# A change to a kernel

A Trainium2 kernel in raw Bass. Each change is traced through the code before it is run; then its result is given, and at the end why.

## The inputs

From the reference program:

~~~python
D_MODEL = 1024
BATCH = 1
SEQ = 256
DEPTH = 1
CHUNK = 64
CONV_CH = D_MODEL
CONV_K = 31
D_INNER = 2 * D_MODEL
HEAD_DIM = 64
N_HEADS = D_INNER // HEAD_DIM
N_GROUPS = 8
HEADS_PER_GROUP = N_HEADS // N_GROUPS
D_STATE = 128
SSM_CONV_K = 4
XBC_CH = D_INNER + 2 * N_GROUPS * D_STATE
FFN_HIDDEN = ((8 * D_MODEL // 3 + 255) // 256) * 256
RMS_EPS = 1e-6
LN_EPS = 1e-5
OFF_Z = 2 * CONV_CH
OFF_XBC = OFF_Z + D_INNER
OFF_DT = OFF_XBC + XBC_CH
OFF_GATE = OFF_DT + N_HEADS
IN_COLS = OFF_GATE + 2 * D_MODEL
LRU_HEADS = 16
LRU_HEAD_DIM = 64
D_LRU = LRU_HEADS * LRU_HEAD_DIM
SC_GROUPS = 8
SC_GROUP_DIM = 64
D_SC = SC_GROUPS * SC_GROUP_DIM
D_MIX = D_LRU + D_SC
D_IN = 2 * D_LRU + 3 * D_SC
LRU_CONV_WIDTH = 4
SC_CONV_WIDTH = 3
RG_C = 8.0
D_FF = 3 * D_MODEL
FFN_CONV_WIDTH = 3
EPS = 1e-6
_drawn_inputs = setup_inputs
def setup_inputs(seed=0):
    out = dict(first_inputs(seed))
    for name, value in second_inputs(seed + 1).items():
        if name != "x":
            out[name + "_2"] = value
    return out
def setup_inputs(seed=0):
    import zlib
    import numpy as np
    out = dict(_drawn_inputs(seed))
    spreads = {}
    factors = {'gate_b': 8.0,
     'glu_b': 4.783,
     'conv_ln_b': 5.726,
     'conv_pw_b': 3.452,
     'ssm_conv_b': 2.689,
     'norm1_g_2': 5.926,
     'lru_conv_b_2': 27.568,
     'lru_ba_2': 64.0,
     'lru_bx_2': 64.0,
     'norm2_g_2': 46.376,
     'final_g_2': 7.493}
    for name, (base, spread) in spreads.items():
        noise = np.random.default_rng([zlib.crc32(name.encode()), seed]).standard_normal(out[name].shape)
        drawn = base * np.exp(spread * noise) if base else spread * noise
        out[name] = jnp.asarray(drawn.astype(out[name].dtype))
    for name, factor in factors.items():
        out[name] = (out[name] * factor).astype(out[name].dtype)
    return out
~~~

## The kernel

This version passes the check below. Parts that the changes do not touch are left out, as marked.

~~~python
from contextlib import ExitStack
import numpy as np
import concourse.bass as bass
from concourse import mybir
F32 = mybir.dt.float32
F32R = mybir.dt.float32r
ALU = mybir.AluOpType
ACT = mybir.ActivationFunctionType
P = 128
T = 256
D = 1024
KD = D // P
TT = T // P
PIECE = 8 * P
RING = 8
# ... lines 16 to 18 left out
PAD = CONV_K - 1
# ... lines 20 to 25 left out
FFN = 2816
KF = FFN // P
D_LRU = 1024
D_SC = 512
KSC = D_SC // P
LRU_K = 4
SC_K = 3
# ... lines 33 to 35 left out
RMS_EPS = 1e-6
# ... lines 37 to 52 left out
LRUX0 = DOWN1 + KF
SC0 = LRUX0 + KD
LRUG0 = SC0 + 3 * KSC
# ... lines 56 to 98 left out
def split_order(p, turn=0):
    return sum(q not in NATIVE for q in range(p)) + 1 + (6 if p < GATES0 else 8) * turn
STAGED_FFN1 = KD
class Count:
    def __init__(self, sem):
        self.sem, self.n, self.turn = sem, 0, None
    def value(self):
        return self.n if self.turn is None else self.n + self.per * self.turn
    def up(self, instruction):
        instruction.then_inc(self.sem, 1)
        self.n += 1
        return self.value()
# ... lines 111 to 115 left out
def hybrid_kernel(nc, x_in, weights, params_in, w_dt, lru_w, consts, out):
    cs_dram = nc.dram_tensor("cs_dram", [HEADS + HPG, T], F32).ap()
    stack = ExitStack()
    with stack:
        def sb(name, shape, dt=F32, scope=stack):
            return scope.enter_context(nc.sbuf_tensor(name, shape, dt))
        def sem(name):
            return stack.enter_context(nc.semaphore(name))
# ... lines 124 to 127 left out
        h_hi = sb("h_hi", [P, KD, T], F32R)
        h_lo = sb("h_lo", [P, KD, T], F32R)
# ... lines 130 to 132 left out
        zero = sb("zero", [P, P], F32R)
        mean = sb("mean", [P, T])
        sq_sum = sb("sq_sum", [P, 2, T])
        moment = sb("moment", [P, TT])
        scale = sb("scale", [P, TT])
        stage = sb("stage", [P, 2, T])
        stage2 = sb("stage2", [P, 2, T])
        sp = sb("sp", [P, 8, KD])
        ident = cst[:, 0:P]
        ones = cst[:, P:2 * P]
# ... lines 143 to 149 left out
        sq_wide = sb("sq_wide", [P, KD, PAD + T])
# ... lines 151 to 158 left out
        xdt = sb("xdt", [P, TT, HPG, HD], scope=s3)
# ... lines 160 to 175 left out
        ig = sb("ig", [P, KD, T], scope=s5)
        a_t = sb("a_t", [P, KD, T], scope=s5)
        th = sb("th", [P, KD, T], scope=s5)
        bd = sb("bd", [P, KD, 2, P], scope=s5)
        sc = sb("sc", [P, KSC, T], scope=s5)
        lru = sb("lru", [P, KD, T], scope=s5)
        sc_sum = sb("sc_sum", [P, T], scope=s5)
        u2 = sb("u2", [P, 2, LRU_K - 1 + T], scope=s5)
        s5.close()
        xp, rg = sq_wide, m_wide
        def staging(k):
            return (stage if k % 4 < 2 else stage2)[:, k % 2, :]
        rs, rs2 = mean[:, :], sq_sum[:, 1, :]
        A = [stack.enter_context(nc.psum_tensor(f"A{i}", [P, 512], F32)) for i in range(4)]
# ... lines 190 to 196 stand in the diff
            return DOWN1 + 2 * KD + (DOWN1_REST * (m | 1) + DOWN1_REST - 1) // 8 + 1
        def out2_done(m):
            return OUT2 + KSC + (m | 1) + 1
        def splits_before(m, done, first, end):
# ... lines 201 to 210 stand in the diff
        hi_ready, lo_ready, pieces_done = sem("hi_ready"), sem("lo_ready"), sem("pieces_done")
        constants_written = sem("constants_written")
        squares_ready, sums_ready, squares_summed = sem("squares_ready"), sem("sums_ready"), sem("squares_summed")
        mean_ready, scale_ready, rstd_ready = sem("mean_ready"), sem("scale_ready"), sem("rstd_ready")
        staged, stage_hi, operand_ready = sem("staged"), sem("stage_hi"), sem("operand_ready")
        act_steps, dve_steps, pool_steps = sem("act_steps"), sem("dve_steps"), sem("pool_steps")
        dt_raw_ready, dt_raw_used, cs_ready, tok_psum, scale_read = (
            sem("dt_raw_ready"), sem("dt_raw_used"), sem("cs_ready"), sem("tok_psum"), sem("scale_read"))
        gates_ready, rs_ready, rs2_ready, scaled = sem("gates_ready"), sem("rs_ready"), sem("rs2_ready"), sem("scaled")
        dt_abs, dt_exp = sem("dt_abs"), sem("dt_exp")
        cs_stored, csrow_loaded = sem("cs_stored"), sem("csrow_loaded")
        gate_ready, pairs_drained, drained = sem("gate_ready"), sem("pairs_drained"), sem("drained")
        conv_ready, silu_ready = sem("conv_ready"), sem("silu_ready")
        cb_ready, cb_used, xt_ready, xdt_ready = sem("cb_ready"), sem("cb_used"), sem("xt_ready"), sem("xdt_ready")
        dec_ready, m_ready, y_ready, yz_ready = sem("dec_ready"), sem("m_ready"), sem("y_ready"), sem("yz_ready")
        ysq_ready, first_tap = sem("ysq_ready"), sem("first_tap")
        conv_operand_ready, mixed_ready = sem("conv_operand_ready"), sem("mixed_ready")
        m_copied = sem("m_copied")
        conv_sum_ready, centred, conv_norm, mix_drained = (
            sem("conv_sum_ready"), sem("centred"), sem("conv_norm"), sem("mix_drained"))
        x_new, lru_w_loaded, c_ready, sp_exp = sem("x_new"), sem("lru_w_loaded"), sem("c_ready"), sem("sp_exp")
        copied, xp_ready, bd_ready, bd_drained, a_ready, m2_ready, mult_ready, gelu_ready = (
            sem("copied"), sem("xp_ready"), sem("bd_ready"), sem("bd_drained"), sem("a_ready"), sem("m2_ready"),
# ... lines 234 to 239 stand in the diff
        def dcol(name, c):
            return par[:, bass.ds(c + AT[name], 1)]
        block = stack.enter_context(nc.Block())
        @block.sync
        def _(sp_):
            for half_x in range(2):
                ks = slice(half_x * KD // 2, (half_x + 1) * KD // 2)
                sp_.dma_start(x[:, ks, :], x_in[:, ks, :]).then_inc(x_loaded[half_x], 16)
            sp_.dma_start(par[:, :], params_in).then_inc(const_loaded, 16)
            sp_.dma_start(cst[:, :], consts).then_inc(const_loaded, 16)
            for p, src in enumerate(stream_order()):
                s = p % RING
                if p >= RING:
                    if p - RING in NATIVE:
                        sp_.wait_ge(pieces_done, p - RING + 1)
                    else:
                        sp_.wait_ge(lo_ready, split_order(p - RING))
# ... lines 257 to 264 left out
        def _(pool):
            nc.gpsimd.memset(half[:, :], -0.5).then_inc(constants_written, 1)
            nc.gpsimd.memset(zero[:, :].bitcast(F32), 0.0).then_inc(constants_written, 1)
# ... lines 268 to 270 left out
            def rsqrt(n):
                pool.wait_ge(mean_ready, n)
                nc.gpsimd.tensor_tensor(scale[:, :], moment[:, :], half[:, :], ALU.pow).then_inc(scale_ready, 1)
# ... lines 274 to 276 left out
        def _(pe):
            mm = nc.tensor.matmul
            def tile(slot, j, hi, lo, dst, first, last, free=False):
                wh = w_hi[:, slot, j * P:(j + 1) * P]
                wl = w_lo[:, slot, j * P:(j + 1) * P]
                mm(dst, wh, lo, start=first, stop=False, skip_group_check=free)
                mm(dst, wh, hi, start=False, stop=False, skip_group_check=free)
                return mm(dst, wl, hi, start=False, stop=last, skip_group_check=free)
            def native_loaded(p, turn=0):
                pe.wait_ge(loaded[p % RING], 16 * (p // RING + 1) + 16 * turn)
            def native_piece(p, dst, operand, ready=None):
                native_loaded(p)
                for k in range(KD):
                    if ready is not None:
                        pe.wait_ge(ready, k + 1)
                    ins = mm(dst, raw[:, p % RING, k * P:(k + 1) * P], operand[:, k, :], start=k == 0, stop=k == KD - 1)
                ins.then_inc(pieces_done, 1)
            def chunk_piece(p, turn, dst, hi, lo, operand=None):
                pe.wait_ge(lo_ready, split_order(p, turn))
                for k in range(KD):
                    if operand is not None:
                        pe.wait_ge(operand_ready, operand + k + 1)
                    ins = tile(p % RING, k, hi[:, k, :], lo[:, k, :], dst, k == 0, k == KD - 1)
                ins.then_inc(pieces_done, 1)
            def clear_accumulators():
                for b in range(4):
                    mm(B[:, b, :], zero[:, :], zero[:, :].unsqueeze(1).to_broadcast([P, 4, P]), start=True,
                       stop=False, skip_group_check=True)
            def first_two(p, operand):
                pe.wait_ge(lo_ready, split_order(p + 1))
                for k in range(KD):
                    pe.wait_ge(operand_ready, operand + k + 1)
                    for j in range(2):
# ... lines 310 to 322 stand in the diff
                stay_clocked(bank, 3)
                spread_scale(norm_n, norm_bank)
                stay_clocked(bank, after)
            def scaled_four(p, operand, summed_n, norm_n, banks, norm_bank):
                pe.wait_ge(lo_ready, split_order(p + 3))
                for k in range(KD):
                    pe.wait_ge(operand_ready, operand + k + 1)
                    for j in range(4):
                        ins = tile((p + j) % RING, k, h_hi[:, k, :], h_lo[:, k, :], banks[j], k == 0, k == KD - 1)
                        if k == KD - 1:
                            ins.then_inc(pieces_done, 1)
                chunk_piece(p + 4, 0, banks[4], h_hi, h_lo)
                summed_squares(summed_n, norm_bank)
                pe.wait_ge(lo_ready, split_order(p + 5))
                for k in range(KD):
# ... lines 338 to 361 stand in the diff
                for t in range(TT):
                    ins = mm(bank[:, t:t + 1], sq_sum[:, 0, t * P:(t + 1) * P], ones[:, 0:1], start=True, stop=True)
                ins.then_inc(sums_ready, 1)
            def spread_scale(n, bank=A[3]):
                pe.wait_ge(scale_ready, n)
                for t in range(TT):
                    ins = mm(bank[:, T + t * P:T + (t + 1) * P], scale[:, t:t + 1].to_broadcast([P, P]), ident, start=True,
                             stop=True)
                ins.then_inc(rstd_ready, 1)
            def stay_clocked(bank, n):
                for _ in range(n):
                    mm(bank, zero[:, :], zero[:, :].unsqueeze(1).to_broadcast([P, 4, P]), start=True, stop=True,
                       skip_group_check=True)
            pe.wait_ge(constants_written, 4)
            stay_clocked(A[2][:, :], 14)
            pe.wait_ge(const_loaded, 32)
            summed_squares(1)
            stay_clocked(A[2][:, :], 1)
            spread_scale(1)
            def first_native(p):
                native_loaded(p)
                native_loaded(p + 1)
                for k in range(KD):
                    pe.wait_ge(staged, k + 1)
                    for j in range(2):
                        ins = mm(A[j][:, 0:T], raw[:, p + j, k * P:(k + 1) * P], hf[:, k, :], start=k == 0,
                                 stop=k == KD - 1)
                        if k == KD - 1:
                            ins.then_inc(pieces_done, 1)
            first_native(GLU0)
            for c in range(KD):
                for j in range(2 if c else 0):
                    if c >= 2:
                        pe.wait_ge(pairs_drained, c - 1)
                    p, dst = GLU0 + 2 * c + j, A[2 * (c % 2) + j][:, 0:T]
# ... lines 397 to 428 left out
            def cb(g):
# ... lines 430 to 432 left out
                mm(A[3][:, T:T + P], gb[:, 0, P:T], gb[:, 1, P:T], start=True, stop=True).then_inc(cb_ready, 1)
# ... lines 434 to 449 left out
            def y_sums(g):
# ... lines 451 to 455 left out
                ins.then_inc(sums_ready, 1)
            def y_scale(g):
                spread_scale(g + 2)
            def out_piece(p, turn, g, c):
                native_loaded(p, turn)
                pe.wait_ge(scale_read, g + 2)
                for m in range(KD):
                    ins = mm(acc_out(m), raw[:, p % RING, m * P:(m + 1) * P], yn[:, c, :], start=False, stop=False,
                             skip_group_check=True)
                ins.then_inc(pieces_done, 1)
# ... lines 466 to 481 left out
            for s in range(2 * KD - EARLY):
# ... lines 483 to 487 left out
                if s == 9:
# ... lines 489 to 492 left out
                    ins.then_inc(sums_ready, 1)
# ... lines 494 to 517 left out
            for n in (6, 7):
                chunk_piece(UP1 + n, 0, UP1_BANKS[n], h_hi, h_lo)
# ... lines 520 to 524 left out
            for j in range(UP1_TURNS * 4, KF):
                up_pair(UP1, j, 0, staged, STAGED_FFN1 + j - 1)
            def down_turns(p, turns, operand):
                with pe.Fori(0, turns) as i:
                    for m in range(KD):
                        pe.wait_ge(lo_ready, split_order(p + m, i))
                        if m == 0:
                            pe.wait_ge(operand_ready, i * 8 + (operand + 8))
                        for k in range(8):
                            ins = tile((p + m) % RING, k, hid_hi[:, bass.ds(i * 8 + k, 1), :].rearrange("p a t -> p (a t)"),
                                       hid_lo[:, bass.ds(i * 8 + k, 1), :].rearrange("p a t -> p (a t)"),
                                       acc_out(m), False, False, True)
                        ins.then_inc(pieces_done, 1)
# ... lines 538 to 540 left out
            for n in range(DOWN1_REST * KD):
                p = DOWN1 + 2 * KD + n // 8
                m, k = n // DOWN1_REST, n % DOWN1_REST
                if n % 8 == 0:
                    pe.wait_ge(lo_ready, split_order(p))
                if m == 0:
                    pe.wait_ge(operand_ready, done1 + 2 * KD + k + 1)
                ins = tile(p % RING, n % 8, hid_hi[:, 2 * KD + k, :], hid_lo[:, 2 * KD + k, :], acc_out(m),
                           False, False, True)
                if n % 8 == 7:
                    ins.then_inc(pieces_done, 1)
            spread_residual(5, 13, A[2][:, :])
            ops = done1 + KF
            def block_gates(c):
# ... lines 555 to 580 stand in the diff
                p = OUT2 + n // 8
                m, k = n // KSC, n % KSC
                if n % 8 == 0:
                    native_loaded(p)
                if m == 0:
                    pe.wait_ge(sc_ready, k + 1)
                ins = mm(acc_out(m), raw[:, p % RING, n % 8 * P:(n % 8 + 1) * P], sc[:, k, :], start=False, stop=False,
                         skip_group_check=True)
                if n % 8 == 7:
                    ins.then_inc(pieces_done, 1)
            for m in range(KD):
                p = OUT2 + KSC + m
                native_loaded(p)
                for k in range(KD):
                    if m == 0:
                        pe.wait_ge(lru_ready, k + 1)
                    ins = mm(acc_out(m), raw[:, p % RING, k * P:(k + 1) * P], lru[:, k, :], start=False, stop=False,
                             skip_group_check=True)
                ins.then_inc(pieces_done, 1)
            spread_residual(6, 15, A[2][:, :], 5)
            first_two(UP2, ops)
            up_pair(UP2, 1, 0)
            for j in range(2, 4):
                up_pair(UP2, j, 0, pairs_drained, KD + j - 1)
            with pe.Fori(1, UP2_TURNS) as i:
                for j in range(4):
                    up_pair(UP2, j, i, pairs_drained, i * 4 + (KD + j - 1))
            clear_accumulators()
            down_turns(DOWN2, KF2 // 8, ops + KD)
            spread_residual(7, 16, A[2][:, :], 0)
        @block.scalar
        def _(act):
            F = nc.scalar.activation
            own = Count(act_steps)
            def split_hi(p, turn=0):
                if p >= PIECES or p in NATIVE:
                    return
                s = p % RING
                act.wait_ge(loaded[s], 16 * (p // RING + 1) + 16 * turn)
                if p >= RING:
                    act.wait_ge(pieces_done, p + 1 - RING + 8 * turn)
                F(w_hi[:, s, :], raw[:, s, :], ACT.Copy).then_inc(hi_ready, 1)
            def split_stage(n, dst, turn=0, per=0):
                act.wait_ge(staged, n + 1 + per * turn)
                F(dst, stage[:, n % 2, :], ACT.Copy).then_inc(stage_hi, 1)
            for c in range(KD):
                act.wait_ge(x_loaded[c // (KD // 2)], 16)
                F(acc[:, c, :], x[:, c, :], ACT.Square).then_inc(squares_ready, 1)
            for p in range(2, 4):
                split_hi(p)
            for k in range(KD):
                act.wait_ge(staged, k + 1)
                F(h_hi[:, k, :], hf[:, k, :], ACT.Copy).then_inc(stage_hi, 1)
# ... lines 634 to 637 left out
            for c in range(KD):
                p = GLU0 + 2 * c
                split_hi(p + LEAD)
                act.wait_ge(pieces_done, p + 1)
                if c >= 2:
                    act.wait_ge(pairs_drained, c - 1)
                F(stage2[:, c % 2, :], A[2 * (c % 2)][:, 0:T], ACT.Sigmoid,
                  bias=col("glu_b", KD + c)).then_inc(gate_ready, 1)
                split_hi(p + 1 + LEAD)
                if c == 2:
                    act.wait_ge(dt_abs, 1)
                    n = own.up(F(dtw[0:HEADS, 4, :], dtw[0:HEADS, 3, :], ACT.Abs))
                    act.wait_ge(act_steps, n)
                    F(dtw[0:HEADS, 5, :], dtw[0:HEADS, 4, :], ACT.Exp, scale=-1.0).then_inc(dt_exp, 1)
# ... lines 652 to 661 left out
            def drain_input(s, o, p, turn):
                act.wait_ge(pieces_done, p + 1 + 8 * turn)
# ... lines 664 to 669 left out
            def first_taps(g):
                act.wait_ge(drained, drained_by(g, 3))
                dyn = not isinstance(g, int)
                for j in range(4):
# ... lines 674 to 676 left out
                    F(gb[:, j, :], ubuf[:, j, SSM_K - 1:], ACT.Identity, scale=w, bias=b).then_inc(first_tap, 1)
# ... lines 678 to 692 left out
            def exponents(g):
# ... lines 694 to 699 left out
                act.wait_ge(act_steps, n)
                load_csrow(g + 1)
            def decays(g):
                F(dec[:, :, :], dec[:, :, :], ACT.Exp, scale=-1.0).then_inc(dec_ready, 1)
# ... lines 704 to 728 left out
            def drain_gate(s, n, p):
                act.wait_ge(pieces_done, p + 1)
                F(gates[:, s, :], ring(n), ACT.Identity, bias=col("gate_b", s)).then_inc(drained, 1)
# ... lines 732 to 761 left out
            def conv_operand(c):
                act.wait_ge(conv_norm, c + 1)
                F(acc[:, c, :], acc[:, c, :], ACT.Silu, bias=col("conv_ln_b", c)).then_inc(conv_operand_ready, 1)
            for n in range(2 * KD - EARLY):
# ... lines 766 to 774 left out
                if n == 10:
                    for c in range(KD):
                        act.wait_ge(centred, c + 1)
                        F(v[:, c, 0:T], acc[:, c, :], ACT.Square).then_inc(squares_ready, 1)
# ... lines 779 to 781 left out
            for h in range(2):
                F(gates[:, h * KD:(h + 1) * KD, :], gates[:, h * KD:(h + 1) * KD, :], ACT.Sigmoid).then_inc(gates_ready, 1)
            staged_n = KD
            def mixed_high(m):
                act.wait_ge(mixed_ready, m + 1)
                F(h_hi[:, m, :], mixed[:, m, :], ACT.Copy).then_inc(stage_hi, 1)
# ... lines 788 to 793 left out
            def copy_and_square(src, dst_copy, dst_square):
                F(dst_square, src, ACT.Square).then_inc(squares_ready, 1)
                F(dst_copy, src, ACT.Copy).then_inc(m_copied, 1)
            for m in range(KD):
                split_hi(MIX0 + m + LEAD)
                act.wait_ge(pieces_done, MIX0 + m + 1)
                copy_and_square(A[(72 + m) % 3][:, 0:T], m_wide[:, m, :], sq_wide[:, m, 0:T])
            def residual_squares(n, first=0, end=0):
                for c in range(KD):
# ... lines 803 to 805 left out
                    F(sq_wide[:, c, 0:T], x[:, c, :], ACT.Square).then_inc(squares_ready, 1)
                for p in range(max(end - 2, 0), end):
                    split_hi(p + LEAD)
            def scaled_operand(n, gain, norm_n, scale_of_token):
                for c in range(KD):
                    act.wait_ge(x_new, n + c + 1)
                    F(h_hi[:, c, :], x[:, c, :], ACT.Identity, scale=col(gain, c)).then_inc(stage_hi, 1)
                    F(sq_wide[:, c, 0:T], x[:, c, :], ACT.Square).then_inc(squares_ready, 1)
                act.wait_ge(rstd_ready, norm_n)
                F(rs, scale_of_token, ACT.Copy).then_inc(rs_ready, 1)
            scaled_operand(0, "ffn_pre_g", 12, up1_rstd)
            def ffn_pair(p, turn, n, dst, dyn):
                split_hi(p + LEAD, turn)
                act.wait_ge(scaled, n - (STAGED_FFN1 - 1))
                F(stage2[:, (p // 2) % 2, :], stage2[:, (p // 2) % 2, :], ACT.Silu).then_inc(gate_ready, 1)
# ... lines 821 to 827 left out
            for j in range(4 * UP1_TURNS, KF):
                ffn_pair(UP1 + 2 * j, 0, staged_n + j, hid_hi[:, j, :], False)
            staged_n += KF
            n = own.up(F(sp[:, 0, :], col("lru_lambda_2", 0, KD), ACT.Abs))
            act.wait_ge(act_steps, n)
            F(sp[:, 1, :], sp[:, 0, :], ACT.Exp, scale=-1.0).then_inc(sp_exp, 1)
            for m in range(KD):
                for p in splits_before(m, down1_done, DOWN1, LRUX0):
                    split_hi(p + LEAD)
                act.wait_ge(pieces_done, down1_done(m))
                copy_and_square(acc_out(m), m_wide[:, m, :], sq_wide[:, m, 0:T])
            act.dma_start(bd[:, :, :, :], lru_w).then_inc(lru_w_loaded, 16)
            scaled_operand(KD, "norm1_g_2", 14, rstd)
            def lru_first_tap(c):
                act.wait_ge(copied, c + 1)
                F(xp[:, c, 0:T], u2[:, c % 2, LRU_K - 1:], ACT.Identity, scale=col("lru_conv_w_2", c * LRU_K + LRU_K - 1),
# ... lines 844 to 877 stand in the diff
                F(h_hi[:, k, :], staging(k), ACT.Copy).then_inc(stage_hi, 1)
            staged_n += KD
            def hid2_high(n, b):
                act.wait_ge(staged, n + (staged_n + 1))
                at = slice(n, n + 1) if isinstance(n, int) else bass.ds(n, 1)
                F(hid_hi[:, at, :].rearrange("p a t -> p (a t)"), stage[:, b, :], ACT.Copy).then_inc(stage_hi, 1)
            def gelu2(n, b):
                act.wait_ge(conv2_ready, n + 1)
                F(tap[0][:, b, :], tap[0][:, b, :], ACT.Gelu_apprx_tanh).then_inc(gelu_ready, 1)
            def ffn2_pair(j, i, first=False):
# ... lines 888 to 890 left out
                for half_ in range(2):
                    act.wait_ge(pieces_done, p + half_ + 1 + 8 * i)
# ... lines 893 to 895 left out
                    w2 = col("ffn_conv_w_2", at) if isinstance(n, int) else dcol("ffn_conv_w_2", at)
                    F(tap[half_][:, b, :], A[2 * b + half_][:, 0:T], ACT.Identity, scale=w2).then_inc(tap_ready, 1)
# ... lines 898 to 902 left out
            tap = (stage2, stage3)
# ... lines 904 to 915 left out
        def _(dve):
            V = nc.vector
            own = Count(dve_steps)
            def after(value):
                dve.wait_ge(dve_steps, value)
            def split_lo(p, turn=0):
# ... lines 922 to 924 left out
                dve.wait_ge(hi_ready, split_order(p, turn))
                V.tensor_tensor(w_lo[:, s, :], raw[:, s, :], w_hi[:, s, :].bitcast(F32), ALU.subtract).then_inc(lo_ready, 1)
            def operand_low(n, src, hi, lo):
                dve.wait_ge(stage_hi, n + 1)
                V.tensor_tensor(lo, src, hi.bitcast(F32), ALU.subtract).then_inc(operand_ready, 1)
            def moment_of(n, count, eps, src=sums):
                dve.wait_ge(sums_ready, n)
                return V.tensor_scalar(moment[:, :], src, 1.0 / count, eps, ALU.mult, ALU.add)
# ... lines 933 to 961 left out
            def add_square(src, n0, c):
# ... lines 963 to 965 left out
                dve.wait_ge(squares_ready, n0 + c + 1)
# ... lines 967 to 970 left out
            def add_squares_up():
                after(square_sum_at[1])
                V.tensor_tensor(sq_sum[:, 0, :], sq_sum[:, 0, :], sq_sum[:, 1, :], ALU.add).then_inc(squares_summed, 1)
            def sum_squares(src, n0):
                for c in range(KD):
                    add_square(src, n0, c)
                add_squares_up()
            sum_squares(acc, 0)
            moment_of(1, D, RMS_EPS).then_inc(mean_ready, 1)
# ... lines 980 to 1031 left out
            for c in range(KD):
                p = GLU0 + 2 * c
                dve.wait_ge(pieces_done, p + 2)
                dve.wait_ge(gate_ready, c + 1)
                V.scalar_tensor_tensor(v[:, c, PAD:], A[2 * (c % 2) + 1][:, 0:T], col("glu_b", c), stage2[:, c % 2, :],
                                       ALU.add, ALU.mult).then_inc(pairs_drained, 1)
# ... lines 1038 to 1065 left out
            def masked_scores(g):
                dve.wait_ge(cb_ready, g + 1)
                V.tensor_tensor(cbm[:, :], A[3][:, 0:3 * P], mask, ALU.mult).then_inc(cb_used, 1)
# ... lines 1069 to 1089 left out
            def y_mean(g):
                moment_of(g + 2, 2 * P, RMS_EPS).then_inc(mean_ready, 1)
            def y_normed(g, read=None):
                dyn = not isinstance(g, int)
                dve.wait_ge(rstd_ready, g + 2)
                if read is not None:
                    dve.wait_ge(pieces_done, read)
# ... lines 1097 to 1160 left out
            V.tensor_copy(tok[:, :, :], A[3][:, 0:5 * HEADS].rearrange("p (a b) -> p a b", a=5)).then_inc(scale_read, 1)
# ... lines 1162 to 1189 left out
            dve.wait_ge(sums_ready, 10)
# ... lines 1191 to 1194 left out
            moment_of(11, D, LN_EPS).then_inc(mean_ready, 1)
# ... lines 1196 to 1199 left out
            dve.wait_ge(pieces_done, PW0)
# ... lines 1201 to 1203 left out
            for m in range(KD + 2):
                if m < KD:
                    dve.wait_ge(pieces_done, PW0 + m + 1)
# ... lines 1207 to 1209 left out
                    V.scalar_tensor_tensor(stage2[:, m % 2, :], A[(64 + m) % 3][:, 0:T], col("conv_pw_b", m),
                                           gates[:, m, :], ALU.add, ALU.mult).then_inc(mix_drained, 1)
                if 1 <= m <= KD:
                    after(own.value() - (m < KD))
                    dve.wait_ge(mix_drained, m)
                    V.tensor_tensor(mixed[:, m - 1, :], stage[:, (m - 1) % 2, :], stage2[:, (m - 1) % 2, :],
                                    ALU.add).then_inc(mixed_ready, 1)
# ... lines 1217 to 1221 left out
            def residual_scaled(sums_n, norm_n, gain, next_gain, hi_n, copied_n, sums, rstd):
                moment_of(sums_n, D, RMS_EPS, sums).then_inc(mean_ready, 1)
                dve.wait_ge(rstd_ready, norm_n)
                last = []
                for c in range(KD + 2):
# ... lines 1227 to 1230 left out
                    for k in (0,) if c == 0 else range(max(c - 1, 1), min(c, KD)):
                        after(last[k])
                        V.tensor_tensor(x[:, k, :], x[:, k, :], m_wide[:, k, :], ALU.add).then_inc(x_new, 1)
                    if c >= 2:
                        dve.wait_ge(stage_hi, hi_n + c - 1)
                        V.scalar_tensor_tensor(h_lo[:, c - 2, :], x[:, c - 2, :], col(next_gain, c - 2),
                                               h_hi[:, c - 2, :].bitcast(F32), ALU.mult,
                                               ALU.subtract).then_inc(operand_ready, 1)
            def normed_operand(sums_n, norm_n, gain, hi_n):
                moment_of(sums_n, D, RMS_EPS).then_inc(mean_ready, 1)
                for p in range(UP2 - 2, UP2):
                    split_lo(p + LEAD)
                dve.wait_ge(rstd_ready, norm_n)
                for k in range(KD + 2):
                    if k >= 2:
                        operand_low(hi_n + k - 2, staging(k - 2), h_hi[:, k - 2, :], h_lo[:, k - 2, :])
                    if k < KD:
                        if k >= 4:
                            dve.wait_ge(operand_ready, hi_n + k - 3)
# ... lines 1250 to 1257 left out
            moment_of(13, D, RMS_EPS, up1_sums).then_inc(mean_ready, 1)
# ... lines 1259 to 1269 left out
            def ffn_pair(p, turn, pair, hi, lo, banks=None):
                b = (p // 2) % 2
                if banks is None:
                    banks = A[2 * b][:, 0:T], A[2 * b + 1][:, 0:T]
                dve.wait_ge(pieces_done, p + 1 + 8 * turn)
                dve.wait_ge(staged, pair + (STAGED_FFN1 - 1))
                V.tensor_tensor(stage2[:, b, :], banks[0], rs, ALU.mult).then_inc(scaled, 1)
                split_lo(p + LEAD, turn)
                dve.wait_ge(pieces_done, p + 2 + 8 * turn)
                dve.wait_ge(operand_ready, pair + (hi_n - 1))
                n = own.up(V.tensor_tensor(stage[:, b, :], banks[1], rs, ALU.mult))
                after(n)
                dve.wait_ge(gate_ready, pair + (KD + 1))
                V.tensor_tensor(stage[:, b, :], stage2[:, b, :], stage[:, b, :], ALU.mult).then_inc(staged, 1)
                split_lo(p + 1 + LEAD, turn)
                dve.wait_ge(stage_hi, pair + (hi_n + 1))
                V.tensor_tensor(lo, stage[:, b, :], hi.bitcast(F32), ALU.subtract).then_inc(operand_ready, 1)
# ... lines 1287 to 1294 left out
                             hid_lo[:, at, :].rearrange("p a t -> p (a t)"))
                own.leave(UP1_TURNS - 1)
            for j in range(4 * UP1_TURNS, KF):
                ffn_pair(UP1 + 2 * j, 0, j, hid_hi[:, j, :], hid_lo[:, j, :])
            hi_n += KF
            staged_n += KF
            for c in range(KD):
                for p in splits_before(c, down1_done, DOWN1, LRUX0):
                    split_lo(p + LEAD)
                if c == 0:
                    lru_rates()
# ... lines 1306 to 1312 stand in the diff
            def lru_input(c):
# ... lines 1314 to 1320 stand in the diff
                    if k:
                        after(n)
                    ins = V.scalar_tensor_tensor(xp[:, c, 0:T], u2[:, c % 2, k:k + T], col("lru_conv_w_2", c * LRU_K + k),
                                                 xp[:, c, 0:T], ALU.mult, ALU.add)
                    if k < LRU_K - 2:
                        n = own.up(ins)
                    else:
                        ins.then_inc(xp_ready, 1)
            lru_input(0)
            lru_input(1)
            lru_conv(0)
            split_lo(LRUX0 + LEAD)
            lru_conv(1)
            split_lo(LRUX0 + 1 + LEAD)
            for c in range(2, KD):
                lru_input(c)
                split_lo(LRUX0 + c + LEAD)
                lru_conv(c)
            own.up(V.tensor_tensor(rs2, rs, rs, ALU.mult))
            after(own.value())
            prod = u2
            for n_ in range(3 * KSC):
                k, j = n_ // 3, n_ % 3
                if j == 0:
# ... lines 1345 to 1351 stand in the diff
                    dve.wait_ge(pieces_done, SC0 + n_ + 1)
                    if k == 0:
# ... lines 1354 to 1362 stand in the diff
                        after(n)
                        n = own.up(V.scalar_tensor_tensor(sc_sum[:, :], prod[:, 0, 1 + q:1 + q + T],
                                                          col("sc_conv_w_2", k * SC_K + q), sc_sum[:, :], ALU.mult,
                                                          ALU.add))
                    after(n)
                    n = own.up(V.tensor_tensor(sc_sum[:, :], sc_sum[:, :], rs, ALU.mult))
# ... lines 1369 to 1398 stand in the diff
            lru_output(KD - 1)
            def add_accumulated(done, n0, first=0, end=0):
                for m in range(0, KD, 2):
                    for p in splits_before(m, done, first, end - 2):
                        split_lo(p + LEAD)
                    dve.wait_ge(pieces_done, done(m))
                    for c in (m, m + 1):
                        V.tensor_tensor(x[:, c, :], x[:, c, :], acc_out(c), ALU.add).then_inc(x_new, 1)
                    for c in (m, m + 1):
                        add_square(sq_wide, n0, c)
                add_squares_up()
# ... lines 1410 to 1413 left out
            tap = (stage2, stage3)
            def hid2_product(n, b):
                dve.wait_ge(gelu_ready, n + (KD + 1))
                dve.wait_ge(pairs_drained, n + (KD + 1))
                V.tensor_tensor(stage[:, b, :], tap[0][:, b, :], tap[1][:, b, :], ALU.mult).then_inc(staged, 1)
            def hid2_low(n, b):
                dve.wait_ge(stage_hi, n + (hi_n + 1))
                at = slice(n, n + 1) if isinstance(n, int) else bass.ds(n, 1)
                V.tensor_tensor(hid_lo[:, at, :].rearrange("p a t -> p (a t)"), stage[:, b, :],
                                hid_hi[:, at, :].rearrange("p a t -> p (a t)").bitcast(F32),
                                ALU.subtract).then_inc(operand_ready, 1)
# ... lines 1425 to 1464 left out
            moment_of(17, D, RMS_EPS).then_inc(mean_ready, 1)
# ... lines 1466 to 1572 left out
~~~

## The check

Each version is built for the chip and then run in the instruction-level simulator with its race detector on. The run must end, and the outputs must be finite and agree with the reference within bounds. A version can fail by a data race, a semaphore race, a deadlock, NaN or inf, wrong values, a read of memory that it has not written, or a refusal by the build. The simulator fills memory that was never written with NaN and refuses most reads of bytes that still belong to an earlier tile.

## Change 1, to the kernel above

~~~diff
--- before.py
+++ after.py
@@ -190,7 +190,6 @@
         B = stack.enter_context(nc.psum_tensor("B", [P, 4, 512], F32))
         sums = A[3][:, 0:TT]
         rstd = A[3][:, T:2 * T]
-        new_sums = B[:, 0, 0:TT]
         def acc_out(m):
             return B[:, m // 2, (m % 2) * T:(m % 2 + 1) * T]
         def down1_done(m):
@@ -201,10 +200,13 @@
             return range(done(m - 1) + 1 if m else first, min(done(m) + 1, end))
         UP1_BANKS = [A[n][:, 0:T] for n in range(4)] + [B[:, n, 0:T] for n in (1, 2, 0, 3)]
         up1_sums, up1_rstd = B[:, 3, 0:TT], B[:, 3, T:2 * T]
-        def whole_bank(n):
-            return A[n % 8][:, :] if n % 8 < 4 else B[:, n % 8 - 4, :]
-        def eight_banks(n):
-            return whole_bank(n)[:, 0:T]
+        LRU_BANKS = [A[n][:, 0:T] for n in range(3)] + [B[:, n, 0:T] for n in range(4)] + [A[3][:, 0:T]]
+        SC_BANKS = [A[0][:, 0:T]] + [B[:, n, 0:T] for n in range(4)] + [A[3][:, 0:T]]
+        GATE_BANKS = [A[n][:, 0:T] for n in (1, 2, 0, 3)]
+        def block_bank(c):
+            return A[1 + c % 2]
+        def sc_bank(n):
+            return SC_BANKS[n % 6]
         loaded = [sem(f"loaded{i}") for i in range(RING)]
         x_loaded = [sem("x_loaded0"), sem("x_loaded1")]
         const_loaded, wdt_loaded = sem("const_loaded"), sem("wdt_loaded")
@@ -234,6 +236,7 @@
             sem("mult_ready"), sem("gelu_ready"))
         sc_copied, tap_ready, conv2_ready = sem("sc_copied"), sem("tap_ready"), sem("conv2_ready")
         lru_tap, sc_ready, lru_ready = sem("lru_tap"), sem("sc_ready"), sem("lru_ready")
+        sc_x_used = sem("sc_x_used")
         out_ready, stored = sem("out_ready"), sem("stored")
         def col(name, c, n=1):
             return par[:, AT[name] + c:AT[name] + c + n]
@@ -310,13 +313,6 @@
                         ins = tile((p + j) % RING, k, h_hi[:, k, :], h_lo[:, k, :], A[j][:, 0:T], k == 0, k == KD - 1)
                         if k == KD - 1:
                             ins.then_inc(pieces_done, 1)
-            def sum_square(n0, k):
-                pe.wait_ge(squares_ready, n0 + k + 1)
-                for t in range(TT):
-                    ins = mm(new_sums[:, t:t + 1], sq_wide[:, k, t * P:(t + 1) * P], ones[:, 0:1], start=False,
-                             stop=k == KD - 1, skip_group_check=True)
-                if k == KD - 1:
-                    ins.then_inc(sums_ready, 1)
             def spread_residual(summed_n, norm_n, bank, after=8, norm_bank=A[3]):
                 stay_clocked(bank, 8)
                 summed_squares(summed_n, norm_bank)
@@ -338,24 +334,6 @@
                     if k == 5:
                         spread_scale(norm_n, norm_bank)
                     ins = tile((p + 5) % RING, k, h_hi[:, k, :], h_lo[:, k, :], banks[5], k == 0, k == KD - 1)
-                ins.then_inc(pieces_done, 1)
-            def scaled_start(p, operand, n0, norm_n):
-                pe.wait_ge(lo_ready, split_order(p + 1))
-                mm(new_sums, zero[:, :], zero[:, 0:TT], start=True, stop=False, skip_group_check=True)
-                for k in range(KD):
-                    pe.wait_ge(operand_ready, operand + k + 1)
-                    for j in range(2):
-                        ins = tile((p + j) % RING, k, h_hi[:, k, :], h_lo[:, k, :], A[j][:, 0:T], k == 0, k == KD - 1)
-                        if k == KD - 1:
-                            ins.then_inc(pieces_done, 1)
-                    if k:
-                        sum_square(n0, k - 1)
-                sum_square(n0, KD - 1)
-                pe.wait_ge(lo_ready, split_order(p + 2))
-                for k in range(KD):
-                    if k == 5:
-                        spread_scale(norm_n)
-                    ins = tile((p + 2) % RING, k, h_hi[:, k, :], h_lo[:, k, :], A[2][:, 0:T], k == 0, k == KD - 1)
                 ins.then_inc(pieces_done, 1)
             def summed_squares(n, bank=A[3]):
                 pe.wait_ge(squares_summed, n)
@@ -555,26 +533,36 @@
                 pe.wait_ge(xp_ready, c + 1)
                 if c == 0:
                     pe.wait_ge(lru_w_loaded, 16)
-                mm(whole_bank(c)[:, 0:T], bd[:, c, 0, :], xp[:, c, 0:T], start=True, stop=True)
-                mm(whole_bank(c)[:, T:2 * T], bd[:, c, 1, :], xp[:, c, 0:T], start=True, stop=True).then_inc(bd_ready, 1)
-            scaled_start(LRUX0, ops, 5 * KD, 14)
+                if c >= 2:
+                    pe.wait_ge(bd_drained, c - 1)
+                mm(block_bank(c)[:, 0:T], bd[:, c, 0, :], xp[:, c, 0:T], start=True, stop=True)
+                mm(block_bank(c)[:, T:2 * T], bd[:, c, 1, :], xp[:, c, 0:T], start=True, stop=True).then_inc(bd_ready, 1)
+            scaled_four(LRUX0, ops, 6, 14, LRU_BANKS, A[3])
+            chunk_piece(LRUX0 + 6, 0, LRU_BANKS[6], h_hi, h_lo)
             pe.wait_ge(rs_ready, 2)
-            for c in range(3, KD):
-                chunk_piece(LRUX0 + c, 0, eight_banks(c), h_hi, h_lo)
-                if c >= 4:
-                    block_gates(c - 4)
+            chunk_piece(LRUX0 + 7, 0, LRU_BANKS[7], h_hi, h_lo)
+            for c in range(2):
+                pe.wait_ge(copied, c + 2)
+                block_gates(c)
+            consumed = sc_copied, sc_x_used, sc_ready
             for n in range(3 * KSC):
-                if n < 8:
-                    pe.wait_ge(bd_drained, n + 1)
+                if n < 6:
+                    pe.wait_ge(copied, n + 3 if n else 1)
                 else:
-                    pe.wait_ge(sc_ready, (n - 8) // 3 + 1)
-                chunk_piece(SC0 + n, 0, eight_banks(n), h_hi, h_lo)
-                if n < 4:
-                    block_gates(4 + n)
+                    pe.wait_ge(consumed[(n - 6) % 3], (n - 6) // 3 + 1)
+                chunk_piece(SC0 + n, 0, sc_bank(n), h_hi, h_lo)
+                if n < KD - 2:
+                    block_gates(n + 2)
+            pe.wait_ge(bd_drained, KD)
             for c in range(KD):
-                pe.wait_ge(sc_ready, (c + 4) // 3 + 1)
-                chunk_piece(LRUG0 + c, 0, eight_banks(c + 4), h_hi, h_lo)
-            pe.wait_ge(gelu_ready, 4)
+                if c == 2:
+                    pe.wait_ge(sc_copied, KSC - 1)
+                elif c == 3:
+                    pe.wait_ge(sc_ready, KSC)
+                elif c >= 4:
+                    pe.wait_ge(scaled, KF + c - 3)
+                chunk_piece(LRUG0 + c, 0, GATE_BANKS[c % 4], h_hi, h_lo)
+            pe.wait_ge(sc_ready, KSC)
             clear_accumulators()
             ops += KD
             for n in range(KSC * KD):
@@ -844,34 +832,32 @@
                   bias=col("lru_conv_b_2", c)).then_inc(lru_tap, 1)
             def lru_gates(c):
                 act.wait_ge(bd_ready, c + 1)
-                F(rg[:, c, :], whole_bank(c)[:, 0:T], ACT.Sigmoid, bias=col("lru_ba_2", c)).then_inc(act_steps, 1)
+                F(rg[:, c, :], block_bank(c)[:, 0:T], ACT.Sigmoid, bias=col("lru_ba_2", c)).then_inc(act_steps, 1)
                 own.n += 1
-                F(ig[:, c, :], whole_bank(c)[:, T:2 * T], ACT.Sigmoid, bias=col("lru_bx_2", c)).then_inc(bd_drained, 1)
+                F(ig[:, c, :], block_bank(c)[:, T:2 * T], ACT.Sigmoid, bias=col("lru_bx_2", c)).then_inc(bd_drained, 1)
             for c in range(KD):
                 split_hi(LRUX0 + c + LEAD)
                 lru_first_tap(c)
-                if c >= 5:
-                    lru_gates(c - 5)
             for n in range(3 * KSC):
+                if n < KD:
+                    lru_gates(n)
                 split_hi(SC0 + n + LEAD)
-                if n < 5:
-                    lru_gates(KD - 5 + n)
-                if 5 <= n < 9:
+                if 7 <= n < 11:
                     act.wait_ge(c_ready, 1)
                     act.wait_ge(bd_drained, KD)
-                    for c in range(2 * n - 10, 2 * n - 8):
+                    for c in range(2 * n - 14, 2 * n - 12):
                         own.up(F(a_t[:, c, :], rg[:, c, :], ACT.Exp, scale=sp[:, 7, c:c + 1]))
                         own.up(F(th[:, c, :], rg[:, c, :], ACT.Tanh, scale=sp[:, 7, c:c + 1]))
-                if n == 8:
+                if n == 10:
                     act.wait_ge(act_steps, own.n)
                     F(rg[:, :, :], a_t[:, :, :], ACT.Square).then_inc(a_ready, 1)
-                if n == 11:
-                    act.wait_ge(m2_ready, 1)
-                    F(th[:, :, :], th[:, :, :], ACT.Sqrt, scale=-1.0).then_inc(mult_ready, 1)
             for c in range(KD):
                 split_hi(LRUG0 + c + LEAD)
                 act.wait_ge(scaled, KF + c + 1)
                 F(stage2[:, c % 2, :], stage2[:, c % 2, :], ACT.Gelu_apprx_tanh).then_inc(gelu_ready, 1)
+                if c == 0:
+                    act.wait_ge(m2_ready, 1)
+                    F(th[:, :, :], th[:, :, :], ACT.Sqrt, scale=-1.0).then_inc(mult_ready, 1)
             residual_squares(2 * KD, OUT2, UP2)
             for k in range(KD):
                 act.wait_ge(staged, staged_n + k + 1)
@@ -1306,7 +1292,8 @@
                 add_square(sq_wide, 4 * KD, c)
             add_squares_up()
             residual_scaled(14, 13, "ffn_post_g", "norm1_g_2", hi_n, KD, sums, rstd)
-            moment_of(15, D, RMS_EPS, new_sums).then_inc(mean_ready, 1)
+            sum_squares(sq_wide, 5 * KD)
+            moment_of(15, D, RMS_EPS).then_inc(mean_ready, 1)
             hi_n += KD
             after(own.up(V.memset(u2[:, :, 0:LRU_K - 1], 0.0)))
             dve.wait_ge(rs_ready, 2)
@@ -1314,7 +1301,7 @@
                 dve.wait_ge(pieces_done, LRUX0 + c + 1)
                 if c >= 2:
                     dve.wait_ge(xp_ready, c - 1)
-                V.tensor_tensor(u2[:, c % 2, LRU_K - 1:], eight_banks(c), rs, ALU.mult).then_inc(copied, 1)
+                V.tensor_tensor(u2[:, c % 2, LRU_K - 1:], LRU_BANKS[c], rs, ALU.mult).then_inc(copied, 1)
             def lru_conv(c):
                 dve.wait_ge(lru_tap, c + 1)
                 for k in range(LRU_K - 1):
@@ -1345,7 +1332,7 @@
                     dve.wait_ge(pieces_done, SC0 + n_ + 1)
                     if k >= 2:
                         dve.wait_ge(sc_ready, k - 1)
-                    V.tensor_tensor(stage2[:, k % 2, :], eight_banks(n_), rs2, ALU.mult).then_inc(sc_copied, 1)
+                    V.tensor_tensor(stage2[:, k % 2, :], sc_bank(n_), rs2, ALU.mult).then_inc(sc_copied, 1)
                 split_lo(SC0 + n_ + LEAD)
                 if j == 1:
                     dve.wait_ge(sc_copied, k + 1)
@@ -1354,9 +1341,9 @@
                         dve.wait_ge(xp_ready, KD)
                     else:
                         dve.wait_ge(sc_ready, k)
-                    n = own.up(V.tensor_tensor(prod[:, 0, SC_K:SC_K + T], stage2[:, k % 2, :], eight_banks(n_),
-                                               ALU.mult))
-                    after(n)
+                    V.tensor_tensor(prod[:, 0, SC_K:SC_K + T], stage2[:, k % 2, :], sc_bank(n_),
+                                    ALU.mult).then_inc(sc_x_used, 1)
+                    dve.wait_ge(sc_x_used, k + 1)
                     n = own.up(V.tensor_scalar(sc_sum[:, :], prod[:, 0, 1:1 + T], col("sc_conv_w_2", k * SC_K), None,
                                                ALU.mult))
                     for q in range(1, SC_K):
@@ -1369,30 +1356,30 @@
                 if j == 2:
                     dve.wait_ge(pieces_done, SC0 + n_ + 1)
                     after(n)
-                    V.tensor_tensor(sc[:, k, :], sc_sum[:, :], eight_banks(n_), ALU.mult).then_inc(sc_ready, 1)
-                if n_ == 7:
+                    V.tensor_tensor(sc[:, k, :], sc_sum[:, :], sc_bank(n_), ALU.mult).then_inc(sc_ready, 1)
+                if n_ == 9:
                     dve.wait_ge(bd_drained, KD)
                     own.up(V.tensor_tensor(ig[:, :, :], ig[:, :, :], xp[:, :, 0:T], ALU.mult))
-                if n_ == 10:
-                    dve.wait_ge(a_ready, 1)
-                    V.scalar_tensor_tensor(th[:, :, :], rg[:, :, :], 1.0, th[:, :, :], ALU.add,
-                                           ALU.mult).then_inc(m2_ready, 1)
             dve.wait_ge(sc_ready, KSC)
             def lru_output(c):
                 dve.wait_ge(gelu_ready, c + 1)
                 V.tensor_tensor(lru[:, c, :], xp[:, c, 0:T], stage2[:, c % 2, :], ALU.mult).then_inc(lru_ready, 1)
+            dve.wait_ge(a_ready, 1)
+            V.scalar_tensor_tensor(th[:, :, :], rg[:, :, :], 1.0, th[:, :, :], ALU.add,
+                                   ALU.mult).then_inc(m2_ready, 1)
             for c in range(KD):
                 dve.wait_ge(pieces_done, LRUG0 + c + 1)
                 if c >= 2:
                     dve.wait_ge(lru_ready, c - 1)
-                V.tensor_tensor(stage2[:, c % 2, :], eight_banks(c + 4), rs, ALU.mult).then_inc(scaled, 1)
+                V.tensor_tensor(stage2[:, c % 2, :], GATE_BANKS[c % 4], rs, ALU.mult).then_inc(scaled, 1)
                 split_lo(LRUG0 + c + LEAD)
-                if c == 0:
+                if c == 1:
                     dve.wait_ge(mult_ready, 1)
                     after(own.value())
                     after(own.up(V.tensor_tensor(ig[:, :, :], ig[:, :, :], th[:, :, :], ALU.mult)))
-                n = own.up(V.tensor_tensor_scan(xp[:, c, 0:T], a_t[:, c, :], ig[:, c, :], 0.0, ALU.mult, ALU.add))
+                    own.up(V.tensor_tensor_scan(xp[:, 0, 0:T], a_t[:, 0, :], ig[:, 0, :], 0.0, ALU.mult, ALU.add))
                 if c:
+                    n = own.up(V.tensor_tensor_scan(xp[:, c, 0:T], a_t[:, c, :], ig[:, c, :], 0.0, ALU.mult, ALU.add))
                     after(n - 1)
                     lru_output(c - 1)
             after(n)
~~~

### Trace

1. The diff, hunk by hunk.
   - `new_sums` (B bank 0) goes.
   - `whole_bank`/`eight_banks` become `LRU_BANKS` (A0 A1 A2 B0 B1 B2 B3 A3), `SC_BANKS` (A0 B0 B1 B2 B3 A3), `GATE_BANKS` (A1 A2 A0 A3) and `block_bank` (A1/A2).
   - Semaphore `sc_x_used` is added.
   - PE: `sum_square` and `scaled_start` go. `scaled_four(LRUX0, ops, 6, 14, LRU_BANKS, A[3])` takes over, with new waits for the SC and gate chunks.
   - ACT: gates, Exp/Tanh, Square and Sqrt move later.
   - DVE: `sum_squares(sq_wide, 5 * KD)` is added before `moment_of(15, ...)`. Bank names change, `sc_x_used` replaces an own step, the `m2_ready` product moves after the SC loop, and the `mult_ready` part moves to c == 1.

2. LRU phase banks. `scaled_four` writes pieces 0-3 to A0, A1, A2, B0, piece 4 to B1 and piece 5 to B2. Sums go to A3 columns 0-1 and the spread scale to A3 from T. B0 held acc_out(0) and acc_out(1). Could ACT still be reading them? The first tile waits for `operand_ready` at ops+1, and that increment follows `stage_hi` from `scaled_operand`, which ACT issues after all its copies out of B. The Trainium skill (PSUM page) gives ScalarE and VectorE strict FIFO queues. The squares of every m also had to be summed before norm 13. B3 and A3 come still later. Piece 7 writes A3[0:T] after `rs_ready` 2, which follows `rstd_ready` 14, `scale_ready` and `mean_ready`, so the sums and the scale have been read. Closed.

3. Block gates. c=0 uses A1 (LRU piece 1) after `copied` 2; c=1 uses A2 (piece 2) after `copied` 3. c=2 waits for `bd_drained` 1 and c=7 for 6, each the last user of its bank. Both matmuls of a c use disjoint halves and nothing accumulates across them, so clearing written-bits is harmless. Closed.

4. SC banks. n=0 takes A0 after `copied` 1. n=1 takes B0 (piece 3) after `copied` 4, and n=5 takes A3 (piece 7) after `copied` 8. n=6 reuses A0 after `sc_copied` 1, n=7 reuses B0 after `sc_x_used` 1, and n=8 reuses B1 after `sc_ready` 1. n=11 reuses A3, last read by n=5 (k=1, j=2), and waits for `sc_ready` 2. The readers use `sc_bank(n_)`, the same map. `sc_x_used` rises once per k and is waited for at k+1 before `prod` is read. Closed.

5. Gate banks. c=0,1 use A1,A2 after `bd_drained` 8. c=2 uses A0, last user n=6 (k=2, j=0), after `sc_copied` 3. c=3 uses A3, last user n=11, after `sc_ready` 4. c=4 reuses A1 after `scaled` KF+1, and c=7 reuses A3 after KF+4. `clear_accumulators` follows `sc_ready` 4, covering all B reads. Closed.

6. Could the moved work deadlock? ACT `lru_gates(0)` needs `bd_ready` 1, after LRU piece 7, whose split does not depend on that gate. `lru_gates(2)` needs SC piece 0 issued, already split ahead. DVE at n_=9 needs `bd_drained` 8, which ACT gives at n=7. `a_ready` comes at ACT n=10, and DVE asks for it after n_=11. Sqrt needs `m2_ready`, which DVE issues before its gate loop; ACT reaches it after `scaled` KF+1, DVE's c=0. DVE waits for `mult_ready` only at c=1. No cycle is seen in the printed lines.

7. Scans. At c=1 the ig product, scan 0 and scan 1 each take an own step; n is scan 1, so `after(n - 1)` covers scan 0 before `lru_output(0)`. From c=2 on, n-1 is scan c-1. The ig product waits for `mult_ready` and `own.value()`. Closed.

8. The added `sum_squares(sq_wide, 5 * KD)`. It waits for `squares_ready` 5*KD+3 through 6*KD, which `scaled_operand(KD, "norm1_g_2", ...)` supplies. It ends in `add_squares_up`, which increments `squares_summed`. The removed path summed on PE and never touched that semaphore. What is its number?
   - Spread 13 is `spread_residual(5, 13, ...)`, so the down1 sum is number 5.
   - The new sum is 6, matching `scaled_four(..., 6, 14, ...)`.
   - The OUT2 sum in `add_accumulated` was 6 and is now 7.
   - The DOWN2 sum was 7 and is now 8.

9. Do the later PE waits follow? The unchanged lines are `spread_residual(6, 15, A[2][:, :], 5)` and `spread_residual(7, 16, A[2][:, :], 0)`. `summed_squares(6, ...)` does `pe.wait_ge(squares_summed, 6)`, a value reached back in the LRU phase. Before the change no increment came between numbers 5 and 6 for this phase, so the old wait was exact.

10. What happens at OUT2? PE issues its last OUT2 matmul, then 8 clock-keeping matmuls to A2, passes the stale wait and reads `sq_sum[:, 0, t * P:(t + 1) * P]` as stationary. Meanwhile DVE waits for `pieces_done` out2_done(6), adds the accumulator into x, waits for ACT's squares and writes `sq_sum` in `add_square` and `add_squares_up`. Is there another order? PE's last waits before that read are `lru_ready`, `native_loaded` and the stale one. None follows the new square sums, and DVE's sum writes wait for nothing after PE's read. The Trainium overview page says engines run in parallel unless a semaphore stands between them. The write and the read of `sq_sum[:, 0, :]` are therefore unordered.

11. The same holds at the end: the wait for 7 is met by OUT2's sum while DOWN2's is pending. Counts do not hang, because `sums_ready` still reaches 16 and 17. Values could also be wrong from a partial sum, but the race detector meets the unordered pair first.

12. Weighed up: the bank rotation and the new waits close. The extra `squares_summed` increment leaves two later waits one short, on every schedule. The forecast is a data race on `sq_sum` between VectorE and TensorE at `spread_residual(6, 15, ...)`, with wrong values as the consequence behind it.

Verdict before the run: it fails with a data race (chance of passing: 3 in 100).

### Result

The version failed with a data race.

~~~text
RaceCondition: Single-core race (core 0)
READ(sq_sum) without proper synchronization with prior op WRITE(sq_sum) which is DVE instruction #1023, but this READ is only synchronized with DVE instructions through #1010.
Prior Instruction I-9024 : DVE TensorTensor wait:S[dve_steps]>=520 out=[dt.float32@sq_sum_set:[[512, 128], [1, 256]]] in=[dt.float32@sq_wide_set+1144:[[2288, 128], [1, 256]], dt.float32@sq_sum_set:[[512, 128], [1, 256]]] op=AluOpType.add  update:S[dve_steps]++1
Current Instruction I-4675 :  PE Matmult wait:S[squares_summed]>=6 out=[dt.float32@A3_set:[[512, 128], [1, 1]]] in=[dt.float32@cst_set+128:[[640, 128], [1, 1]], dt.float32@sq_sum_set:[[512, 128], [1, 128]]] start_tensor_calc=True stop_tensor_calc=True tile_size=(128, 128) tile_position=(0, 0) 
~~~

## Trying a fix

Steps 8 to 10 found this fault: the message's PE Matmult with `S[squares_summed]>=6` is `spread_residual(6, 15, ...)`, and the unordered DVE TensorTensor write of `sq_sum` belongs to the seventh sum. Step 11's wait for 7 needs 8 likewise.

~~~diff
--- before.py
+++ after.py
@@ -586,5 +586,5 @@
                              skip_group_check=True)
                 ins.then_inc(pieces_done, 1)
-            spread_residual(6, 15, A[2][:, :], 5)
+            spread_residual(7, 15, A[2][:, :], 5)
             first_two(UP2, ops)
             up_pair(UP2, 1, 0)
@@ -596,5 +596,5 @@
             clear_accumulators()
             down_turns(DOWN2, KF2 // 8, ops + KD)
-            spread_residual(7, 16, A[2][:, :], 0)
+            spread_residual(8, 16, A[2][:, :], 0)
         @block.scalar
         def _(act):
~~~

Each of the two late reads of `sq_sum` now waits for its own sum: OUT2 is number 7 and DOWN2 is number 8. The norm numbers 15 and 16 count `scale_ready`, which the change leaves alone. Both sums precede their waits without needing the PE read, so no deadlock follows. The risk left is a second fault in the rotated banks or in a left-out line that the first race hid. Chance of passing: 85 in 100.

The patched version passed the check.

The run confirms both renumbered waits together: 7 for the OUT2 sum and 8 for the DOWN2 sum. Neither was tested alone, and the patched version was not run on a chip. The calls of `add_accumulated` for OUT2 and DOWN2 stand in left-out lines, so the numbers 7 and 8 rest on the old waits for 6 and 7, the one added sum and this run. The patch cures the fault and adds no more order than the reads need. It gives up no part of the change and no safe overlap, and the printed code shows no other wait on `squares_summed` left to mend.

## Why change 1 failed

A read must be ordered after the last write of its bytes, and a count already reached orders nothing newer. The rule comes from the message and the code. Before the change the PE path left `squares_summed` alone, so 6 and 7 named the OUT2 and DOWN2 sums exactly. A chip would be harmed too: the overview page of the Trainium skill calls unsynchronised concurrent access a real hazard. PE could sum partial or old squares (not run).

The trace in hindsight. The verdict before the run was right. Steps 8 to 10 decided it, and they hold. Step 11's second fault is real by count; no run showed it alone, and the patched version mends it as well. The passing run supports the closed doubts about the bank rotation, `sc_x_used` and the moved ACT and DVE work, since that code is unchanged there. That settles the simulator check only.

To carry over. When a change adds an increment to a counting semaphore, for instance by moving a reduction to a path that raises it, recount every wait for a later increment of that semaphore, including those in unchanged lines outside the diff.
